# A change to a kernel

A Trainium2 kernel in raw Bass. Each change is traced through the code before it is run; then its result is given, and at the end why.

## The inputs

From the reference program:

~~~python
D_MODEL = 1024
BATCH = 1
SEQ = 1024
DEPTH = 1
DEC_BATCH = 8
DEC_SEQ = 4
PAST_LEN = 1024
PAGE_SIZE = 128
HEAD_DIM = 64
N_HEADS_A = D_MODEL // HEAD_DIM
D_ATTN = N_HEADS_A * HEAD_DIM
DILATED_BRANCHES = ((128, 1), (512, 4), (2048, 16))
MAX_WINDOW = max(w for w, _ in DILATED_BRANCHES)
BLK = 128
ATTN_SCALE = HEAD_DIM ** -0.5
N_BUCKETS = 32
MAX_EXACT = N_BUCKETS // 2
MAX_DISTANCE = MAX_WINDOW
SSM_HEAD_DIM = 64
N_HEADS_S = D_MODEL // SSM_HEAD_DIM
D_SSM = N_HEADS_S * SSM_HEAD_DIM
SSM_GROUPS = 2
D_STATE = 128
CONV_WIDTH = 4
CONV_DIM = D_SSM + 2 * SSM_GROUPS * D_STATE
SSD_CHUNK = 128
D_MIX = D_ATTN + D_SSM
D_IN_PROJ = 3 * D_ATTN + D_SSM + CONV_DIM + N_HEADS_S
D_FF = 4 * D_MODEL
EPS = 1e-6
kernel_name = 'hymba_dilated_ssd_decoder_step'
_drawn_inputs = setup_inputs
def setup_inputs(seed: int = 0) -> dict:
    key = jax.random.key(seed)
    ks = jax.random.split(key, 24)
    nrm = jax.random.normal
    win_buf = min(MAX_WINDOW, PAST_LEN)
    def gain(k, n):
        return 1.0 + 0.05 * nrm(k, (DEPTH, n), jnp.float32)
    dt0 = jnp.exp(jax.random.uniform(ks[12], (DEPTH, N_HEADS_S), jnp.float32, math.log(1e-3), math.log(1e-1)))
    return {
        'x_prompt': nrm(ks[0], (BATCH, SEQ, D_MODEL), jnp.float32),
        'x_sample': nrm(ks[1], (DEC_BATCH, DEC_SEQ, D_MODEL), jnp.float32),
        'cache_attn_k': nrm(ks[2], (DEPTH, DEC_BATCH, win_buf, N_HEADS_A, HEAD_DIM), jnp.float32),
        'cache_attn_v': nrm(ks[3], (DEPTH, DEC_BATCH, win_buf, N_HEADS_A, HEAD_DIM), jnp.float32),
        'state_conv': nrm(ks[4], (DEPTH, DEC_BATCH, CONV_WIDTH - 1, CONV_DIM), jnp.float32),
        'state_ssm': 0.1 * nrm(ks[5], (DEPTH, DEC_BATCH, N_HEADS_S, SSM_HEAD_DIM, D_STATE), jnp.float32),
        'norm_mix': gain(ks[6], D_MODEL),
        'w_in': nrm(ks[7], (DEPTH, D_MODEL, D_IN_PROJ), jnp.float32) * D_MODEL ** -0.5,
        'q_norm': gain(ks[8], HEAD_DIM),
        'k_norm': gain(ks[9], HEAD_DIM),
        'rel_bias': 0.5 * nrm(ks[10], (N_BUCKETS, N_HEADS_A), jnp.float32),
        'conv_w': nrm(ks[11], (DEPTH, CONV_WIDTH, CONV_DIM), jnp.float32) * CONV_WIDTH ** -0.5,
        'conv_b': 0.01 * nrm(ks[13], (DEPTH, CONV_DIM), jnp.float32),
        'dt_bias': dt0 + jnp.log(-jnp.expm1(-dt0)),
        'a_log': jnp.log(jax.random.uniform(ks[14], (DEPTH, N_HEADS_S), jnp.float32, 1.0, 16.0)),
        'd_skip': 1.0 + 0.1 * nrm(ks[15], (DEPTH, N_HEADS_S), jnp.float32),
        'ssm_norm': gain(ks[16], D_SSM),
        'w_out': nrm(ks[17], (DEPTH, D_MIX, D_MODEL), jnp.float32) * D_MIX ** -0.5,
        'norm_ffn': gain(ks[18], D_MODEL),
        'w_up': nrm(ks[19], (DEPTH, D_MODEL, D_FF), jnp.float32) * D_MODEL ** -0.5,
        'w_down': nrm(ks[20], (DEPTH, D_FF, D_MODEL), jnp.float32) * D_FF ** -0.5,
    }
def setup_inputs(seed=0):
    import zlib
    import numpy as np
    out = dict(_drawn_inputs(seed))
    spreads = {}
    factors = {'q_norm': 8.0, 'conv_b': 2.808}
    for name, (base, spread) in spreads.items():
        noise = np.random.default_rng([zlib.crc32(name.encode()), seed]).standard_normal(out[name].shape)
        drawn = base * np.exp(spread * noise) if base else spread * noise
        out[name] = jnp.asarray(drawn.astype(out[name].dtype))
    for name, factor in factors.items():
        out[name] = (out[name] * factor).astype(out[name].dtype)
    return out
~~~

## The kernel

This version passes the check below. Parts that the changes do not touch are left out, as marked.

~~~python
import math
from contextlib import ExitStack
from dataclasses import dataclass
import numpy as np
import concourse.bass as bass
from concourse import mybir
from concourse.alu_op_type import AluOpType as ALU
ACT = mybir.ActivationFunctionType
F32 = mybir.dt.float32
F32R = mybir.dt.float32r
AX = mybir.AxisListType.X
P = 128
D = 1024
KD = D // P
# ... lines 15 to 17 left out
NS = NB_DEC * T_DEC
# ... lines 19 to 22 left out
NH = D // HD
NPAIR = NH // 2
XBC = 1536
# ... lines 26 to 29 left out
QK_TILES, XBC_TILES, Z_TILES = 2 * KD, XBC // P, KD
# ... lines 31 to 62 left out
    same = rs[:, None] // T_DEC == s[None, :] // T_DEC
# ... lines 64 to 141 left out
class Ring:
    def __init__(self, kit, mem):
        def sb(n, d=F32):
            return mem.enter_context(kit.nc.sbuf_tensor(n, [P, 2, D], d))
# ... lines 146 to 182 left out
def project(kit, small, ring, x_hi, x_lo, x_rinv, neg_a):
# ... lines 184 to 188 left out
    with ExitStack() as mem:
        def sb(n, s, d=F32):
            return mem.enter_context(nc.sbuf_tensor(n, s, d))
# ... lines 192 to 220 left out
        dist_made, dist_copied, zeroed, q_scaled = (kit.sems(n) for n in ("dist_made", "dist_copied", "proj_zeroed",
# ... lines 222 to 233 left out
        with nc.Block() as block:
            @block.sync
            def _(sp):
# ... lines 237 to 245 left out
                def load_v(o):
                    if o == 0:
                        sp.wait_ge(dist_made, 1)
                    else:
                        sp.wait_ge(vw_split, V_PARTS * o)
                    w = KD * V_WIDTH[o]
                    sp.dma_start(v_raw[:, 0:w], dram["w_vdt"] if o == DT_GROUP else dram["w_v"][V_ORDER[o]]
                                 ).then_inc(vw_loaded, 16)
# ... lines 254 to 260 left out
                for n in range(2, NQ + 2):
# ... lines 262 to 266 left out
                    if n == 6:
                        load_v(0)
                    if n == 12:
                        load_v(1)
                store(NQ - 4)
                for n, (o, t) in enumerate(items):
                    s, rows, g = n % 3, rows_of(t), V_ORDER[o]
                    if t == 0 and o + 2 < VG:
                        load_v(o + 2)
# ... lines 276 to 286 left out
                sp.wait_ge(rows_dt_stored, 16 * (NPAIR + 1))
# ... lines 288 to 428 left out
            def _(act):
# ... lines 430 to 434 left out
                act.activation(head_one[:, 0:PAR_END], small[:], ACT.Copy)
                for k in range(KD):
                    act.wait_ge(x_loaded[min(k, 4 + k // 6)], 16)
                    act.activation(x_hi[:, k, :], x[:, k, :], ACT.Copy,
# ... lines 439 to 443 left out
                def evict(t):
# ... lines 445 to 447 left out
                    act.activation(grouped(raw[:, t % 3, :]), in_banks(acc[t % 2]), ACT.Copy).then_inc(evicted, 1)
# ... lines 449 to 459 left out
                def cast_high(t):
# ... lines 461 to 463 left out
                    act.activation(high[:], outs[:, t % 2, 0:SEQ], ACT.Copy).then_inc(highs_made, 1)
# ... lines 465 to 471 left out
                act.activation(head_one[:], kit.c(C_HEADONE, P), ACT.Copy)
# ... lines 473 to 490 left out
                def keep_v(n):
# ... lines 492 to 496 left out
                    act.activation(v_out[0:rows, s, :], v_bank(n)[0:rows, 0:VW], ACT.Copy,
                                   scale=rtok[0:rows, t:t + 1]).then_inc(v_copied, 1)
                act.wait_ge(x_inverted, 1)
                for n in range(len(items)):
# ... lines 501 to 505 left out
                    if n == 6:
                        skew(NPAIR - 1)
# ... lines 508 to 520 left out
            def _(dve):
                dve.memset(rel_aug[NBUCKET:NBUCKET + 1, :], 1.0).then_inc(ones_set, 1)
                dve.memset(rtok[:], 1.0).then_inc(zeroed, 1)
                dve.memset(dt_raw[:, NT, :], 0.0).then_inc(zeroed, 1)
# ... lines 525 to 540 left out
                dve.wait_ge(zeroed, 2)
# ... lines 542 to 569 left out
                def keep_dt(n):
# ... lines 571 to 573 left out
                    if t == 0:
                        dve.wait_ge(dt_loaded, 32)
                        dve.wait_ge(zeroed, 2)
# ... lines 577 to 593 left out
TICKS = 12
# ... lines 595 to 600 left out
def tick_table():
    score, piece = {}, {}
    for h in range(NH):
        for qt in sorted(range(NT), key=lambda q: RANK[q]):
            score.setdefault(TICKS * (h - 1) + SCORE_TICK[qt], []).append((h, qt))
        for i in range(TICKS):
            piece[TICKS * h + i] = (h, 0, i) if i < HALF else (h, 1, i - HALF)
    return score, piece
def weave(kit, block, opening, ring, x_hi, x_lo, x_rinv, neg_a):
# ... lines 610 to 612 left out
    NX, NZ, BASE = XBC_TILES, Z_TILES, QK_TILES
# ... lines 614 to 654 left out
    for n in busy:
# ... lines 656 to 658 left out
        busy[n] += 0.16 * (n - 1 in score) + 0.69 * (n in ends) + 0.7 * (n % TICKS == 9)
# ... lines 660 to 675 left out
    def stores(d):
        return 16 * (min(d, NX) + d) + 32 * max(d - ND + 1, 0)
    with ExitStack() as mem:
        def sb(n, s, d=F32):
            return mem.enter_context(nc.sbuf_tensor(n, s, d))
# ... lines 681 to 689 left out
        past_s = sb("conv_past", [P, XBC_TILES, NB_DEC * (WIDTH - 1)])
        taps = sb("conv_taps", [P, XBC_TILES, WIDTH + 1])
        tail = sb("conv_tail", [P, XBC_TILES, (NB_DEC + 1) * (WIDTH - 1)])
        half, th = sb("silu_half", [P, PRE]), sb("silu_tanh", [P, CONV])
# ... lines 694 to 699 left out
        qk_loaded, v_loaded, qk_cast, v_cast, v_split = (kit.sems(f"att_{n}") for n in (
            "qkloaded", "vloaded", "qkcast", "vcast", "vsplit"))
        (scored, biased, exped, inverted, normed, flipped, hi_kept, lo_kept, multiplied, o_split, o_kept) = (
            kit.sems(f"att_{n}") for n in ("scored", "biased", "exped", "inverted", "normed", "flipped", "hi", "lo",
                                           "multiplied", "osplit", "okept"))
        mix_stored = kit.sems("mix_stored", 2)
# ... lines 706 to 708 left out
        feat_stored, tail_stored = kit.sems("feat_stored"), kit.sems("tail_stored")
        woven = Woven(ring=ring, scored=scored, biased=biased, flipped=flipped, multiplied=multiplied, lo_kept=lo_kept,
                      o_split=o_split, o_kept=o_kept, evicted=evicted, feat_stored=feat_stored, mix_stored=mix_stored,
                      tail_stored=tail_stored, dense=BASE + ND, tiles=ND, xbc_stores=stores(NX), stores=stores(ND))
# ... lines 713 to 720 left out
        def _(sp):
# ... lines 722 to 732 left out
            def load_v(f):
                if f >= 1:
                    sp.wait_ge(v_split, 2 * f)
                sp.dma_start(v_raw[:], dram["v"][0:SEQ, f * P:(f + 1) * P].rearrange("(t p) c -> p t c", p=P)
                             ).then_inc(v_loaded, 16)
# ... lines 738 to 742 left out
            load_v(0)
            load_bias(1)
            for n in range(FIRST - 1, LAST + 1):
# ... lines 746 to 749 left out
                h = n // TICKS + 1
                if n == FIRST + 1:
                    load_qk(1)
                if n >= 0 and h < NH:
                    if n % TICKS == 1 and h + 1 < NH:
                        load_bias(h + 1)
                    if n % TICKS == 4 and h + 1 < NH:
                        load_qk(h + 1)
                    if n % TICKS == 10 and h % 2 == 1 and h + 1 < NH:
                        load_v((h + 1) // 2)
# ... lines 760 to 800 left out
        def _(pe):
# ... lines 802 to 831 left out
            def turn(n, h, g, b):
# ... lines 833 to 839 left out
                mm.then_inc(flipped, 1)
# ... lines 841 to 879 left out
        def _(dve):
            def add_out(h, g):
                dve.wait_ge(o_split, 2 * h + g + 1)
                if h >= 2 and g == 0:
                    dve.wait_ge(mix_stored[h % 2], 16 * (h // 2))
                elif h == 0 and g == 0:
                    dve.wait_ge(opening.rows_stored, 16)
                dve.tensor_tensor(oT[h % 2 * HD:(h % 2 + 1) * HD, g * 512:(g + 1) * 512], o_parts[:, 0, :],
                                  o_parts[:, 1, :], ALU.add).then_inc(o_kept, 1)
# ... lines 889 to 897 left out
            def bias_min(h, qt):
# ... lines 899 to 904 left out
                if before >= 0:
                    dve.wait_ge(flipped, TICKS * before + (qt if qt < HALF else HALF + qt) + 1)
# ... lines 907 to 911 left out
            def evict(d):
# ... lines 913 to 928 left out
                else:
                    dve.wait_ge(feat_stored, stores(d))
# ... lines 931 to 934 left out
            def convolve(d, t):
                w = taps[:, d, t:t + 1]
                if t == 0:
                    dve.wait_ge(evicted, 3 * (d + 1))
                    dve.wait_ge(padded, d + 3)
                    if d >= 1:
                        dve.wait_ge(feat_stored, stores(d))
# ... lines 942 to 958 left out
            def split_v(h):
                dve.wait_ge(v_cast, h + 1)
# ... lines 961 to 964 left out
            for n in range(FIRST - 1, END + 1):
# ... lines 966 to 977 left out
                h = n // TICKS + 1
                if n >= 0 and h < NH and n % TICKS == 9:
# ... lines 980 to 985 left out
        def _(act):
            def split_out(h, g):
                act.wait_ge(multiplied, TICKS * h + (HALF if g == 0 else TICKS))
                if 2 * h + g:
                    act.wait_ge(o_kept, 2 * h + g)
                act.activation(o_parts[:, 0, :], pv_ps[0:HD, :], ACT.Copy)
                act.activation(o_parts[:, 1, :], pv_ps[HD:P, :], ACT.Copy).then_inc(o_split, 1)
# ... lines 993 to 996 left out
            def keep_high(n, h, g, b):
                off = group_cols(g, b)
                act.wait_ge(flipped, n + 1)
                if n >= TURNED:
                    act.wait_ge(multiplied, n - TURNED + 1)
                act.activation(p_hi[:, n % TURNED, off:512], t_ps[n % 2][:, off:512], ACT.Copy).then_inc(hi_kept, 1)
            def cast_k(h):
# ... lines 1004 to 1006 left out
                act.activation(k_two[:], k_raw[:], ACT.Copy).then_inc(qk_cast, 1)
            def cast_q(h, rows):
                act.activation(q_high[rows, :], q_raw[0:HD, :], ACT.Copy).then_inc(qk_cast, 1)
            def cast_q_low(h):
                act.activation(q_low[0:HD, :], q_raw[HD:P, :], ACT.Copy).then_inc(qk_cast, 1)
            def cast_v(h):
                act.wait_ge(v_loaded, 16 * (h // 2 + 1))
                if h >= 2:
                    act.wait_ge(multiplied, TICKS * (h - 1))
                act.activation(v_two[:, h % 2, :, 0:HD], v_raw[:, :, h % 2 * HD:(h % 2 + 1) * HD],
                               ACT.Copy).then_inc(v_cast, 1)
            def store_out(h):
                act.wait_ge(o_kept, 2 * h + 2)
                act.dma_start(dram["mix"][h * HD:(h + 1) * HD, :], oT[h % 2 * HD:(h % 2 + 1) * HD, :]
                              ).then_inc(mix_stored[h % 2], 16)
# ... lines 1022 to 1035 left out
            def store_feat(d):
                if d < NX:
                    rows = dram["xbc"][d * P:(d + 1) * P, :]
                    act.wait_ge(activated, d + 1)
                    act.dma_start(rows[:, 0:SEQ], half[:, 0:SEQ]).then_inc(feat_stored, 16)
                    act.dma_start(rows[:, SEQ:NTOK].rearrange("p (b t) -> p b t", b=NB_DEC),
                                  sample(half)[:, :, 0:T_DEC]).then_inc(feat_stored, 16)
                else:
                    rows = dram["z"][(d - NX) * P:(d - NX + 1) * P, :]
                    for g, (c, w) in enumerate(GROUPS if d == ND - 1 else ((0, NTOK),)):
                        act.wait_ge(activated, d + g + 1)
                        act.dma_start(rows[:, c:c + w], half[:, c:c + w]).then_inc(feat_stored, 16)
# ... lines 1048 to 1052 left out
            act.activation(cum_t, pv_ps[:, 3 * P:4 * P], ACT.Copy).then_inc(opening.sums_kept, 1)
            act.wait_ge(opening.sums_kept, 1)
            act.dma_start(dram["cum_rows"], cum_t).then_inc(opening.rows_stored, 16)
            act.activation(opening.cum[:].rearrange("p n h -> p (n h)"), pv_ps[:, 0:P], ACT.Copy).then_inc(opening.sums_kept, 1)
            act.activation(opening.decays[:].rearrange("p s n h -> p (s n h)"), pv_ps[:, 0:3 * P],
                           ACT.Exp).then_inc(opening.sums_kept, 1)
            for n in range(FIRST - 1, END + 1):
# ... lines 1060 to 1067 left out
                h = n // TICKS + 1
                if n >= 0 and h < NH:
                    if n % TICKS == 1:
                        cast_k(h)
                        cast_q(h, slice(0, HD))
                    if n % TICKS == 2:
                        cast_q(h, slice(HD, P))
                    if n % TICKS == 3:
                        cast_q_low(h)
                    if n % TICKS == 8:
# ... lines 1078 to 1087 left out
    return woven
@dataclass
class Woven:
# ... lines 1091 to 1093 left out
    flipped: object
# ... lines 1095 to 1097 left out
    o_kept: object
    evicted: object
    feat_stored: object
    mix_stored: object
# ... lines 1102 to 1104 left out
    xbc_stores: int
    stores: int
class Opening:
    def __init__(self, kit, mem):
        def sb(n, s):
            return mem.enter_context(kit.nc.sbuf_tensor(n, s, F32))
# ... lines 1111 to 1116 left out
class Ahead:
    def __init__(self, kit, mem, sems):
        def sb(n, s):
            return mem.enter_context(kit.nc.sbuf_tensor(n, s, F32))
        self.w_raw, self.stage = sb("wo_raw", [P, 2, D]), sb("stage", [P, 3, NTOK])
        self.o_tok = sb("sa_otok", [P, WQ])
        self.xbc, self.zT, self.dt = sb("ss_xbc", [P, XBC_TILES, NS]), sb("ss_z", [P, KD, NS]), sb("ss_dt", [NS, NH])
# ... lines 1124 to 1130 left out
    def load(self, sp, dram):
        sp.dma_start(self.xbc[:], dram["xbc"][:, SEQ:NTOK].rearrange("(f p) t -> p f t", p=P)).then_inc(self.loaded, 16)
# ... lines 1133 to 1146 left out
def mixers(kit, block, opening, woven, ahead, skip, y_all, y_sums):
# ... lines 1148 to 1150 left out
    KB = NPAIR // KP
    VS = 3
    with ExitStack() as mem:
        def sb(n, s, d=F32):
            return mem.enter_context(nc.sbuf_tensor(n, s, d))
        def ps(n, w):
            return mem.enter_context(nc.psum_tensor(n, [P, w], F32))
        dt, cum, decays = opening.dt, opening.cum, opening.decays
        zT, b_tok = sb("ssd_z", [P, KD, P]), sb("ssd_btok", [P, 2 * P])
        q_all, bias, bias_new = sb("sa_q", [P, NPAIR, NS]), sb("sa_bias", [R, NKEYS]), sb("sa_biasnew", [R, T_DEC])
        low, den, rden = sb("sa_min", [R, 1]), sb("sa_den", [R, 1]), sb("sa_rden", [P, 1])
        xdt, xw, xbc_odd = sb("ssd_xdt", [P, D]), sb("ssd_xw", [P, D]), sb("ssd_xbc1", [P, XBC_TILES, P])
# ... lines 1163 to 1170 stand in the diff
        v_lo, v_hi = sb("sa_vlo", [P, VT, D], F32R), sb("sa_vhi", [P, VS, D], F32R)
        new_stack, state = sb("sa_vnew", [P, D], F32R), sb("ssd_state", [P, D])
        skipped, own = sb("ssd_skip", [P, KD, P]), sb("sa_own", [P, D])
        sq = skipped
        o_tok = ahead.o_tok
        x_ps, in_ps, off_ps = (ps(f"ssd_{n}", 512) for n in ("xturn", "in", "off"))
        s_ps = ps("sa_s", 1024)
        misc_ps, y_ps, t_ps = ps("ssd_misc", 512), ps("ssd_yturn", 512), ps("sa_t", 512)
        mixed = Mixed()
        loaded, rows_loaded = kit.sems("ssd_loaded", 2), kit.sems("ssd_rows", 2)
        z_loaded = kit.sems("ssd_zloaded")
        (zeroed, x_turned, bcb_made, x_kept, xdt_made, xw_made, btok_kept, cb_masked,
         seg_low, seg_exp, mix_made, in_made, off_made, y_scaled, y_summed, y_turned, skip_made, y_skipped,
         state_made, state_decayed, state_summed, gated, squared, sq_summed, normed, norm_kept, stored) = (
             kit.sems(f"ssd_{n}") for n in (
                 "zeroed", "xturned", "bcb", "xkept", "xdtdone", "xwdone", "btokkept",
# ... lines 1187 to 1190 left out
        common, new_loaded, q_loaded, placed, new_biased = (kit.sems(f"sa_{n}") for n in (
            "common", "newloaded", "qloaded", "placed", "newbias"))
        (k_used, biased, exped, inverted, spread, p_flipped, p_kept, p_split, v_cast, v_split, v_used, owned,
         gathered, o_kept) = (
# ... lines 1195 to 1199 left out
        mixed.normed, mixed.norm_kept, mixed.v_used, mixed.owned, mixed.o_kept = normed, norm_kept, v_used, owned, o_kept
# ... lines 1201 to 1207 left out
        def half(g):
            return slice(g * 512, (g + 1) * 512)
        @block.sync
        def _(sp):
            def load_chunk(n):
                j, cols = n % 2, slice(n * P, (n + 1) * P)
                if n >= 2:
                    sp.wait_ge(skip_made, n - 1)
                sp.dma_start(xbc[j][:], dram["xbc"][:, cols].rearrange("(f p) t -> p f t", p=P)).then_inc(loaded[j], 16)
# ... lines 1217 to 1221 left out
            def load_rows(n):
                if n >= 2:
                    sp.wait_ge(in_made, 2 * (n - 1))
                sp.dma_start(mixm[n % 2][:].rearrange("p h t -> p (h t)"),
                             dram["cum_rows"][n * NH:(n + 1) * NH, :].rearrange("h t -> (h t)").partition_broadcast(P)
                             ).then_inc(rows_loaded[n % 2], 16)
# ... lines 1228 to 1234 left out
            def load_v(b):
                for t in range(VT):
                    if b >= 1:
                        sp.wait_ge(v_used, VT * (b - 1) + t + 1)
                    sp.dma_start(v[:, t, :], dram["cache_v"][b][:, t * D:(t + 1) * D]).then_inc(v_loaded[t], 16)
            qk = dram["qk"].rearrange("(f p) t -> p f t", p=P)
            sp.wait_ge(woven.ring.split, 2 * woven.dense)
            sp.dma_start(q_all[:], qk[:, 0:NPAIR, SEQ:NTOK]).then_inc(q_loaded, 16)
            sp.wait_ge(woven.scored, NT * NH)
            for u in range(KB):
                sp.dma_start(kT[:, u, :, FAR + DENSE:],
                             qk[:, NPAIR + u * KP:NPAIR + (u + 1) * KP, SEQ:NTOK]).then_inc(q_loaded, 16)
            load_k(0)
            sp.wait_ge(kit.skewed, 16 * 2 * T_DEC)
# ... lines 1249 to 1267 stand in the diff
            for n in range(NC):
                if n >= 1 and n + 1 < NC:
                    load_rows(n + 1)
                if n + 1 < NC:
                    load_k(n + 1)
                if n:
                    load_z(n)
                if n + 1 < NC:
                    load_v(n + 1)
                if n + 2 < NC:
                    load_chunk(n + 2)
# ... lines 1279 to 1281 left out
            sp.dma_start(dram["ssm_p"], state[:]).then_inc(stored, 16)
            sp.wait_ge(stored, 16)
        @block.tensor
        def _(pe):
            def sample_scores(b, u):
# ... lines 1287 to 1293 left out
                for c, w in ((0, 512), (512, NKEYS - 512)):
                    for i in range(KP):
                        f = u * KP + i
                        mm = pe.matmul(s_ps[i * R:(i + 1) * R, c:c + w], q_diag[:, f, :], kT[:, u, i, c:c + w],
                                       start=(f < KP), stop=(f >= NPAIR - KP))
                mm.then_inc(k_used, 1)
            def sample_turn(b):
                pe.wait_ge(exped, 2 * b + 2)
                if b:
                    pe.wait_ge(o_kept, b)
                kit.settle(pe)
                for t in range(VT):
                    pe.transpose(t_ps[:, t * R:(t + 1) * R], probs[:, t * P:(t + 1) * P], kit.c(C_IDENT, R, R))
                pe.transpose(t_ps[0:3 * NS, VT * R:NKT * R], probs[:, VT * P:NKEYS + 2 * NS],
                             kit.c(C_IDENT, R, R)).then_inc(p_flipped, 1)
            def sample_values(b, t):
                u = VT * b + t
# ... lines 1311 to 1317 stand in the diff
                                     start=(t == 0), stop=(t == VT - 1))
                def high_by_low(c):
                    return pe.matmul(s_ps[0:R, c:c + 512], p_turned[:, t, 0:R], v_lo[:, t, c:c + 512],
                                     start=False, stop=False)
                first, second = (high_by_low, stacked) if t == VT - 1 else (stacked, high_by_low)
                for c in (0, 512):
                    first(c)
                for c in (0, 512):
                    mm = second(c)
                mm.then_inc(v_used, 1)
            def sample_new_values(b):
                for c in (0, 512):
                    pe.matmul(s_ps[0:R, c:c + 512], p_new[:], new_stack[:, c:c + 512], start=False, stop=False)
            def sample_gather(b):
                pe.wait_ge(owned, b + 1)
                for j in range(QUARTERS):
                    mm = pe.matmul(t_ps[j * NS:(j + 1) * NS, 0:WQ], kit.c(C_SEL + NS - (b + 1) * T_DEC, NS),
                                   own[:, j * WQ:(j + 1) * WQ], start=True, stop=True)
                mm.then_inc(gathered, 1)
            def turn_out():
                pe.wait_ge(o_kept, NB_DEC)
# ... lines 1339 to 1341 left out
            def turn_x(n, g):
# ... lines 1343 to 1346 left out
                for f in range(4):
                    mm = pe.transpose(x_ps[:, f * P:(f + 1) * P], xbc[n % 2][:, 4 * g + f, :], kit.c(C_IDENT, P))
# ... lines 1349 to 1357 left out
            def norm_sums(n):
                pe.wait_ge(sq_summed, 2 * (n + 1))
                pe.wait_ge(btok_kept, min(n + 3, NC))
                pe.wait_ge(cb_masked, min(n + 3, NC))
                for g in range(2):
                    mm = pe.matmul(misc_ps[:, g * P:(g + 1) * P], kit.c(C_ONES, P), sq[:, 4 * g, :],
                                   start=True, stop=True)
                mm.then_inc(normed, 1)
            def off(n, g):
                if g:
                    pe.wait_ge(y_scaled, 2 * n + 1)
# ... lines 1369 to 1376 stand in the diff
                    pe.wait_ge(state_summed, 2 * n + 1)
                else:
                    pe.wait_ge(y_scaled, 2 * n + 2)
                    pe.wait_ge(xw_made, n + 1)
                    pe.wait_ge(btok_kept, n + 1)
                pe.matmul(off_ps[:], b_tok[:, g * P:(g + 1) * P], xw[:, half(g)], start=True,
                          stop=True).then_inc(state_made, 1)
            def inner(n, g):
                if g == 0:
                    pe.wait_ge(x_kept, 2 * n + 2)
                if 2 * n + g:
# ... lines 1388 to 1394 left out
            def chunk_start(n):
# ... lines 1396 to 1403 left out
                for g in range(2):
                    pe.transpose(misc_ps[:, g * P:(g + 1) * P], xbc[j][:, KD + g, :], kit.c(C_IDENT, P))
                for g in range(2):
                    mm = pe.matmul(misc_ps[:, (2 + g) * P:(3 + g) * P], xbc[j][:, KD + g, :],
                                   xbc[j][:, KD + 2 + g, :], start=True, stop=True)
                mm.then_inc(bcb_made, 1)
            pe.wait_ge(woven.biased, NT * NH)
            for u in range(KB):
                sample_scores(0, u)
            pe.wait_ge(woven.lo_kept, TICKS * NH)
            pe.wait_ge(woven.evicted, 3 * woven.tiles)
            pe.wait_ge(woven.o_split, 2 * NH)
# ... lines 1416 to 1418 left out
            for n in range(NC):
# ... lines 1420 to 1433 left out
                sample_turn(n)
                inner(n, 1)
                sample_values(n, 0)
                if n + 1 < NC:
                    chunk_start(n + 1)
                else:
                    norm_sums(n - 1)
                sample_values(n, 1)
                if n + 1 < NC:
                    turn_x(n + 1, 0)
# ... lines 1444 to 1449 stand in the diff
                    if n:
                        norm_sums(n - 1)
                sample_values(n, 3)
                sample_values(n, 4)
            mixed.pe_tail = turn_y, sample_gather, turn_out, norm_sums
        @block.gpsimd
        def _(pool):
            def place(b):
                if b:
                    pool.wait_ge(k_used, KB * b)
                for h in range(2):
# ... lines 1461 to 1463 left out
                    cols = bass.AP(rows.tensor, rows.offset + h * T_DEC,
                                   [list(rows.ap[0]), [R + 2 * T_DEC, NPAIR], [1, T_DEC]])
# ... lines 1466 to 1474 left out
            def weigh_x(n):
                pool.wait_ge(x_kept, 2 * n + 2)
                if n:
                    pool.wait_ge(state_made, 2 * n)
                pool.tensor_tensor(heads(xw[:]), heads(xdt[:]), per_head(decays[:, 1, n, :]), ALU.mult).then_inc(xw_made, 1)
            def skip_x(n):
# ... lines 1481 to 1483 left out
                pool.tensor_tensor(skipped[:], xbc[n % 2][:, 0:KD, :],
# ... lines 1485 to 1490 left out
                pool.tensor_tensor(by_group[:, :, 0], by_group[:, :, 0], by_group[:, :, 1], ALU.add).then_inc(sq_summed, 1)
            pool.wait_ge(woven.scored, NT * NH)
            pool.memset(q_diag[:], 0.0).then_inc(zeroed, 1)
            pool.wait_ge(q_loaded, 16 * (KB + 1))
            pool.wait_ge(zeroed, 1)
            place(0)
            pool.wait_ge(common, 16)
            pool.tensor_copy(bias_new[:], bias[:, FAR + DENSE:NKEY]).then_inc(zeroed, 1)
            pool.wait_ge(zeroed, 2)
            pool.memset(bias[:, FAR + DENSE + T_DEC:NKEYS], -NEG).then_inc(zeroed, 1)
# ... lines 1501 to 1515 stand in the diff
                pool.wait_ge(off_made, 2 * n + 2)
                if n:
                    pool.wait_ge(state_summed, 2 * n)
                pool.tensor_tensor(heads(state[:]), heads(state[:]), per_head(decays[:, 2, n, :]),
                                   ALU.mult).then_inc(state_decayed, 1)
                if n + 1 < NC:
                    place(n + 1)
                    if n:
                        sum_squares(n - 1)
                    weigh_x(n + 1)
# ... lines 1526 to 1531 left out
        def _(act):
# ... lines 1533 to 1542 left out
            def keep_b(n):
# ... lines 1544 to 1546 left out
                act.activation(b_tok[:], misc_ps[:, 0:2 * P], ACT.Copy).then_inc(btok_kept, 1)
            def keep_probs(b):
# ... lines 1549 to 1551 left out
                act.activation(p_turned[:, :, 0:R], t_ps[:, 0:VT * R].rearrange("p (t r) -> p t r", t=VT),
                               ACT.Copy).then_inc(p_kept, 1)
                act.activation(p_new[0:3 * NS, :], t_ps[0:3 * NS, VT * R:NKT * R], ACT.Copy).then_inc(p_kept, 1)
            def spread_den(b):
                act.wait_ge(inverted, b + 1)
                act.activation(rden[R:P, :], rden[0:R, :], ACT.Copy).then_inc(spread, 1)
            def cast_v(b, t):
                u = VT * b + t
                act.wait_ge(v_loaded[t], 16 * (b + 1))
                if u >= VS:
                    act.wait_ge(v_used, u - VS + 1)
                act.activation(v_hi[:, u % VS, :], v[:, t, :], ACT.Copy).then_inc(v_cast, 1)
# ... lines 1564 to 1567 left out
                               scale=-1.0).then_inc(exped, 1)
                act.wait_ge(exped, 2 * b + 1)
                act.activation(probs[:, 0:NKEYS], probs[:, 0:NKEYS], ACT.Exp, bias=low[:], scale=-1.0,
                               accum_out=den[:]).then_inc(exped, 1)
            def square(n):
                act.wait_ge(gated, n + 1)
                if n:
                    act.wait_ge(normed, n)
                act.wait_ge(y_skipped, 2 * n + 2)
                act.activation(sq[:], y_all[:, :, n * P:(n + 1) * P], ACT.Square).then_inc(squared, 1)
            for q in range(4):
# ... lines 1579 to 1591 stand in the diff
                keep_probs(n)
                spread_den(n)
                if n + 1 < NC:
                    cast_v(n, 3)
                    keep_b(n + 1)
                    cast_v(n, 4)
                    for q in range(4):
                        segment(n + 1, q)
            mixed.act_tail = square, cast_v
        @block.vector
        def _(dve):
            def mix(n, q):
# ... lines 1604 to 1606 left out
                dve.tensor_tensor(m, m, cb[:, q // 2, :].unsqueeze(1).broadcast_to([P, 4, P]),
                                  ALU.mult).then_inc(mix_made, 1)
            def mask_cb(n):
# ... lines 1610 to 1612 left out
                dve.tensor_tensor(cb[:], misc_ps[:, 2 * P:4 * P].rearrange("p (g t) -> p g t", g=2),
# ... lines 1614 to 1617 left out
            def add_skip(n, g):
                dve.wait_ge(y_turned, 2 * n + g + 1)
                dve.wait_ge(skip_made, n + 1)
                dve.tensor_tensor(y_chunk(n, g), y_ps[:].rearrange("p (f t) -> p f t", f=4),
                                  skipped[:, 4 * g:4 * g + 4, :], ALU.add).then_inc(y_skipped, 1)
# ... lines 1623 to 1634 left out
            def scale_off(n, g):
# ... lines 1636 to 1638 left out
                dve.tensor_tensor(heads(y[n % 2][:, half(g)]), heads(off_ps[:]), per_head(decays[:, 0, n, 8 * g:8 * g + 8]),
                                  ALU.mult).then_inc(y_scaled, 1)
            def add_state(n, g):
                dve.wait_ge(state_made, 2 * n + g + 1)
                dve.wait_ge(state_decayed, n + 1)
                dve.tensor_tensor(state[:, half(g)], state[:, half(g)], off_ps[:], ALU.add).then_inc(state_summed, 1)
# ... lines 1645 to 1660 left out
                dve.wait_ge(biased, 2 * b + 1)
                dve.tensor_tensor_reduce(out=probs[:, 0:NKEYS], in0=s_ps[0:R, 0:NKEYS], in1=probs[:, 0:NKEYS], scale=1.0,
                                         scalar=3e38, op0=ALU.add, op1=ALU.min, accum_out=low[:]).then_inc(biased, 1)
            def invert(b):
                dve.wait_ge(exped, 2 * b + 2)
                dve.reciprocal(rden[0:R, :], den[:]).then_inc(inverted, 1)
            def split_probs(b):
                dve.wait_ge(p_kept, 2 * b + 2)
                dve.tensor_tensor(p_turned[:, :, R:2 * R], t_ps[:, 0:VT * R].rearrange("p (t r) -> p t r", t=VT),
                                  p_turned[:, :, 0:R].bitcast(F32), ALU.subtract).then_inc(p_split, 1)
                dve.tensor_tensor(p_new[2 * NS:3 * NS, :], t_ps[2 * NS:3 * NS, VT * R:NKT * R],
# ... lines 1672 to 1682 stand in the diff
                dve.wait_ge(v_used, VT * (b + 1))
                if b:
                    dve.wait_ge(gathered, b)
                dve.wait_ge(spread, b + 1)
                dve.scalar_tensor_tensor(out=own[:], in0=s_ps[:], scalar=rden[:], in1=kit.c(C_DIAG, D), op0=ALU.mult,
                                         op1=ALU.mult).then_inc(owned, 1)
            def keep_out(b):
                dve.wait_ge(gathered, b + 1)
                if b:
                    dve.wait_ge(o_kept, b)
# ... lines 1693 to 1699 stand in the diff
            mask_cb(0)
            scale_off(0, 0)
            mix(0, 0)
            scale_off(0, 1)
            for q in range(1, 4):
                mix(0, q)
            for n in range(NC):
# ... lines 1707 to 1715 stand in the diff
                    keep_out(n - 1)
                add_state(n, 0)
                if n:
                    gate(n - 1)
                invert(n)
                add_inner(n, 0)
                add_state(n, 1)
                if n == 0:
                    split_v(0, 0)
                split_probs(n)
# ... lines 1726 to 1744 left out
            mixed.dve_tail = keep_own, add_skip, gate, keep_out, keep_norm, split_v
    return mixed
def outward(kit, block, mixed, ahead, spent, neg_a, skip, gain, gain_ffn, h, y_sums):
# ... lines 1748 to 1757 left out
    with ExitStack() as mem:
        def sb(n, s, d=F32):
            return mem.enter_context(nc.sbuf_tensor(n, s, d))
        w_raw, stage, xbc, zT, dt = ahead.w_raw, ahead.stage, ahead.xbc, ahead.zT, ahead.dt
        with ExitStack() as early:
            def sb(n, s, d=F32):
                return early.enter_context(nc.sbuf_tensor(n, s, d))
            state = sb("ss_state", [P, 3, D])
            x_tok, xdt, xw = sb("ss_x", [P, WQ]), sb("ss_xdt", [P, WQ]), sb("ss_xw", [P, WQ])
        def sb(n, s, d=F32):
            return mem.enter_context(nc.sbuf_tensor(n, s, d))
# ... lines 1769 to 1777 left out
        with ExitStack() as early:
            def sb(n, s, d=F32):
                return early.enter_context(nc.sbuf_tensor(n, s, d))
            sq_s, b_tok, cb = sb("ys_sq", [P, KD, NS]), sb("ss_btok", [P, P]), sb("ss_cb", [P, NS])
# ... lines 1782 to 1785 left out
        with ExitStack() as early:
            in_ps, off_ps = (early.enter_context(nc.psum_tensor(f"ss_{n}", [P, D], F32)) for n in ("in", "off"))
# ... lines 1788 to 1803 left out
        (dta_made, x_turned, bc_made, sums_made, kept, cb_masked, steps_made, seg_made, seg_exp, mix_made, xdt_made,
         xw_made, in_made, in_kept, zeroed, owned, off_made, off_summed, state_made, total_made, total_exp, decayed,
# ... lines 1806 to 1874 left out
        def _(sp):
# ... lines 1876 to 1887 left out
            def load_state(b):
                if b >= 3:
                    sp.wait_ge(state_stored[b % 3], 16 * (b // 3))
                sp.dma_start(state[:, b % 3, :], dram["state_in"][b]).then_inc(state_loaded[b % 3], 16)
# ... lines 1892 to 1937 left out
        def _(pe):
# ... lines 1939 to 1953 left out
            def carried(b):
# ... lines 1955 to 1958 left out
                for j in range(QUARTERS):
                    mm = pe.matmul(off_ps[quarter(j), 0:WQ], c_own[:, b % 2, j // 2, :],
                                   state[:, b % 3, j * WQ:(j + 1) * WQ], start=(b == 0), stop=(b == NB_DEC - 1))
# ... lines 1962 to 1991 left out
            pe.wait_ge(mixed.o_kept, NB_DEC)
            pe.wait_ge(mixed.norm_kept, mixed.chunks)
            pe.wait_ge(loaded, 112)
            for half in range(2):
                for j in range(QUARTERS):
                    mm = pe.matmul(in_ps[quarter(j), half * P:(half + 1) * P], xbc[:, 2 * j + half, :], kit.c(C_IDENT, P),
# ... lines 1998 to 2000 left out
            for j in range(QUARTERS):
                pe.matmul(misc_ps[quarter(j), 0:P], xbc[:, KD + j // 2, :], kit.c(C_IDENT, P), start=True, stop=True)
            for j in range(QUARTERS):
                mm = pe.matmul(misc_ps[quarter(j), P:P + NS], xbc[:, KD + j // 2, :], xbc[:, KD + 2 + j // 2, :],
# ... lines 2005 to 2007 left out
            for s, m in enumerate((C_UPPER_S, C_LOWER_S)):
                for j in range(QUARTERS):
                    mm = pe.matmul(off_ps[quarter(j), 512 + s * HQ:512 + (s + 1) * HQ], kit.c(m, NS, NS),
# ... lines 2011 to 2013 left out
            for j in range(QUARTERS):
                mm = pe.matmul(off_ps[quarter(j), 0:HQ * NS], kit.c(C_LOWER_S, NS, NS),
# ... lines 2016 to 2124 left out
        def _(act):
            def cast_a(k):
                act.wait_ge(a_loaded[k % 3], 16 * (k // 3 + 1))
                act.activation(m_hi[:, k, 0:SEQ], stage[:, k % 3, 0:SEQ], ACT.Copy).then_inc(a_hi_made, 1)
# ... lines 2129 to 2145 left out
            for half in range(2):
                act.activation(m_hi[:, half:KD:2, SEQ:NTOK], out_turned(half), ACT.Copy).then_inc(as_made, 1)
# ... lines 2148 to 2150 left out
            act.activation(x_tok[:], in_ps[:, 0:WQ], ACT.Copy).then_inc(kept, 1)
            act.wait_ge(sums_made, 1)
            act.activation(decays[:].rearrange("p s h -> p (s h)"), off_ps[:, 512:512 + 2 * HQ], ACT.Exp).then_inc(kept, 1)
            act.wait_ge(seg_made, 1)
            act.activation(mixm[:].rearrange("p h t -> p (h t)"), off_ps[:, 0:HQ * NS], ACT.Exp).then_inc(seg_exp, 1)
            act.wait_ge(bc_made, 1)
            act.activation(b_tok[:], misc_ps[:, 0:P], ACT.Copy).then_inc(kept, 1)
# ... lines 2158 to 2161 left out
            for b in range(NB_DEC):
                act.wait_ge(updated, b + 1)
                act.dma_start(dram["ssm_s"][b], state[:, b % 3, :]).then_inc(state_stored[b % 3], 16)
            def cast_b(k):
                act.wait_ge(a_used, k + 1)
                act.wait_ge(y_scaled, k + 1)
                act.activation(m_hi[:, k, 0:SEQ], h[:, k, 0:SEQ], ACT.Copy).then_inc(b_hi_made, 1)
# ... lines 2169 to 2176 left out
            act.activation(m_hi[:, :, SEQ:NTOK], yT, ACT.Copy).then_inc(ys_hi, 1)
# ... lines 2178 to 2184 left out
            def cast_x(k):
                act.wait_ge(b_used, k + 1)
                act.activation(m_hi[:, k, :], h[:, k, :], ACT.Copy, scale=gain_ffn[:, k:k + 1]).then_inc(x_hi_made, 1)
# ... lines 2188 to 2198 left out
            with act.Fori(0, NFC) as i:
                for f in range(FT):
# ... lines 2201 to 2208 left out
                    act.activation(r_hi[:, f, :], r_sq[:, j, :], ACT.Copy).then_inc(r_hi_made[j], 1)
# ... lines 2210 to 2216 left out
        def _(dve):
# ... lines 2218 to 2234 left out
            def own_rows(b):
# ... lines 2236 to 2239 left out
                dve.tensor_tensor(c_own[:, b % 2], xbc[:, KD + 2:KD + 4, :],
# ... lines 2241 to 2243 left out
            def decay(b):
                dve.wait_ge(total_exp, 1)
                dve.wait_ge(off_made, b + 1)
                dve.tensor_tensor(heads(state[:, b % 3, :]), heads(state[:, b % 3, :]), per_head(total[:, b, :], P),
                                  ALU.mult).then_inc(decayed, 1)
            def update(b):
                dve.wait_ge(state_made, 2 * (b + 1))
                dve.wait_ge(decayed, b + 1)
                dve.tensor_tensor(state[:, b % 3, :], state[:, b % 3, :], in_ps[:], ALU.add).then_inc(updated, 1)
# ... lines 2253 to 2261 left out
            keep_own, add_skip, gate, keep_out, keep_norm, split_v = mixed.dve_tail
# ... lines 2263 to 2268 left out
            add_skip(last, 0)
            keep_own(last)
            split_a(2)
            add_skip(last, 1)
# ... lines 2273 to 2294 left out
            dve.tensor_tensor(cb[:], misc_ps[:, P:P + NS], kit.c(C_UPPER_S, NS), ALU.mult).then_inc(cb_masked, 1)
            dve.wait_ge(cb_masked, 1)
            dve.wait_ge(seg_exp, 1)
            dve.tensor_tensor(mixm[:], mixm[:], cb[:].unsqueeze(1).broadcast_to([P, HQ, NS]), ALU.mult).then_inc(mix_made, 1)
# ... lines 2299 to 2302 left out
            for q in range(KD - 1, QS):
                if q % KD == KD - 1 and q < QS - 1:
                    evict(q // KD)
                if q == KD:
                    dve.wait_ge(in_made, 1)
                    dve.tensor_copy(y[:], in_ps[:, 0:WQ]).then_inc(in_kept, 1)
                    dve.tensor_tensor(skipped[:], xbc[:, 0:KD, :], skip[:].unsqueeze(2).broadcast_to([P, KD, NS]),
# ... lines 2310 to 2321 left out
                if q == max(STATE_AT):
                    dve.wait_ge(off_made, NB_DEC)
                    dve.wait_ge(in_made, 1)
                    dve.tensor_tensor(quarter_heads(xdt[:]), quarter_heads(off_ps[:, 0:WQ]), per_head(decays[:, 0, :], P, HD, HQ),
# ... lines 2326 to 2412 left out
def build(nc, dram):
    with ExitStack() as stack:
        kit = Kit(nc, stack, dram)
        small = stack.enter_context(nc.sbuf_tensor("params", [P, PAR_END], F32))
        neg_a = stack.enter_context(nc.sbuf_tensor("neg_a", [P, NH], F32))
# ... lines 2418 to 2421 left out
        with ExitStack() as mem:
            x_hi = mem.enter_context(nc.sbuf_tensor("u_hi", [P, KD, NTOK], F32R))
            x_lo = mem.enter_context(nc.sbuf_tensor("u_lo", [P, KD, NTOK], F32R))
            x_rinv = mem.enter_context(nc.sbuf_tensor("x_rinv", [P, NTOK], F32))
# ... lines 2426 to 2430 left out
            woven = weave(kit, block, start_of_scan, ring, x_hi, x_lo, x_rinv, neg_a)
# ... lines 2432 to 2436 left out
        mixed = mixers(kit, block, start_of_scan, woven, ahead, skip, h, y_sums)
# ... lines 2438 to 2447 left out
def lay_out(a):
    f = {k: np.asarray(v) for k, v in a.items()}
    w_in = f["w_in"][0]
    q, k, v, z, xbc, dt = np.split(w_in, [D, 2 * D, 3 * D, 4 * D, 4 * D + XBC], axis=1)
# ... lines 2452 to 2465 left out
    out = {
        "x": x.T,
        "w_feat": tiles(np.concatenate([q, k, xbc, z], axis=1), P, P),
        "w_v": w_v.reshape(VG, P, KD * VW), "w_vdt": w_vdt.reshape(P, KD * (VW + NH)),
        "conv_taps": taps.reshape(WIDTH + 1, XBC_TILES, P).transpose(2, 1, 0),
        "conv_past": f["state_conv"][0].reshape(NB_DEC * (WIDTH - 1), XBC_TILES, P).transpose(2, 1, 0),
        "dt_bias": f["dt_bias"].reshape(NH), "a_log": f["a_log"].reshape(NH), "rel_bias": f["rel_bias"],
        "params": params,
        "cache_k": ck.reshape(NB_DEC, FAR + DENSE, NPAIR, P).transpose(0, 3, 2, 1).reshape(NB_DEC, P, -1),
# ... lines 2475 to 2482 left out
_OUTS = {"y": (D, NTOK), "qk": (2 * D, NTOK), "v": (NTOK, D), "conv_tail": (P, XBC_TILES * 27),
         "ssm_p": (NSTATE, D), "ssm_s": (NB_DEC, NSTATE, D)}
_SCRATCH = {"xbc": (XBC, NTOK), "z": (D, NTOK), "dt": (NPAD, NH), "mix": (D, SEQ), "table": (NH, LLEN), "bias_rows": (NH * P, SEQ),
            "bias_sample": (NH * T_DEC, NKEY), "qk_low": (2 * D, SEQ), "cum_rows": (NT * NH, P), "part": (D, NTOK)}
def kernel(**inputs):
# ... lines 2488 to 2502 left out
    conv = tail.reshape(P, XBC_TILES, (NB_DEC + 1) * (WIDTH - 1)).transpose(2, 1, 0).reshape(NB_DEC + 1, WIDTH - 1, XBC)
# ... lines 2504 to 2516 left out
~~~

## The check

Each version is built for the chip and then run in the instruction-level simulator with its race detector on. The run must end, and the outputs must be finite and agree with the reference within bounds. A version can fail by a data race, a semaphore race, a deadlock, NaN or inf, wrong values, a read of memory that it has not written, or a refusal by the build. The simulator fills memory that was never written with NaN and refuses most reads of bytes that still belong to an earlier tile.

## Change 1, to the kernel above

~~~diff
--- before.py
+++ after.py
@@ -1163,8 +1163,8 @@
         p_new, p_turned = sb("sa_pnew", [P, R], F32R), sb("sa_pT", [P, VT, 2 * R], F32R)
         probs, _ = sb("sa_p", [R, NKEYS + 2 * NS]), sb("sa_gap", [P, 152])
         kT, q_diag = sb("sa_k", [P, KB, KP, NKEYS]), sb("sa_qdiag", [P, NPAIR, R])
-        mixm_even, xbc_even = sb("ssd_m0", [P, NH, P]), sb("ssd_xbc0", [P, XBC_TILES, P])
-        y_even, cb, y_odd, mixm_odd = sb("ssd_y0", [P, D]), sb("ssd_cb", [P, 2, P]), sb("ssd_y1", [P, D]), sb("ssd_m1", [P, NH, P])
+        y_even, cb, mixm_even = sb("ssd_y0", [P, D]), sb("ssd_cb", [P, 2, P]), sb("ssd_m0", [P, NH, P])
+        xbc_even, y_odd, mixm_odd = sb("ssd_xbc0", [P, XBC_TILES, P]), sb("ssd_y1", [P, D]), sb("ssd_m1", [P, NH, P])
         mixm, xbc, y = (mixm_even, mixm_odd), (xbc_even, xbc_odd), (y_even, y_odd)
         with nc.sbuf_tensor("sa_v", [P, VT, D], F32) as v:
             pass
@@ -1249,19 +1249,19 @@
             sp.dma_start(bias[:, 0:NKEY], dram["bias_sample"]).then_inc(common, 16)
             sp.wait_ge(opening.rows_stored, 16)
             sp.wait_ge(woven.biased, NT * NH)
+            sp.wait_ge(woven.flipped, TICKS * NH)
+            sp.wait_ge(woven.feat_stored, woven.xbc_stores)
+            load_chunk(0)
             sp.wait_ge(woven.multiplied, TICKS * NH)
             load_rows(0)
+            load_v(0)
+            load_rows(1)
             sp.wait_ge(woven.ring.made, woven.dense)
-            sp.wait_ge(woven.feat_stored, woven.xbc_stores)
-            load_chunk(0)
-            sp.wait_ge(woven.o_kept, 2 * NH)
-            load_v(0)
+            load_chunk(1)
             sp.wait_ge(woven.feat_stored, woven.stores)
             for i in range(3):
                 sp.dma_start(own[i * NS:(i + 1) * NS, :], dram["v"][SEQ:NTOK, :]).then_inc(new_loaded, 16)
             load_z(0)
-            load_rows(1)
-            load_chunk(1)
             sp.wait_ge(woven.tail_stored, 16)
             for j in range(2):
                 sp.wait_ge(woven.mix_stored[j], 16 * NPAIR)
@@ -1311,7 +1311,7 @@
                 if t == 0:
                     pe.wait_ge(p_kept, 2 * b + 2)
                     pe.wait_ge(p_split, 2 * b + 2)
-                pe.wait_ge(v_cast, 1 + u + 1)
+                pe.wait_ge(v_cast, u + 1 if u < VS else u + 2)
                 pe.wait_ge(v_split, 1 + u + 1)
                 def stacked(c):
                     return pe.matmul(s_ps[:, c:c + 512], p_turned[:, t, :], v_hi[:, u % VS, c:c + 512],
@@ -1369,8 +1369,9 @@
                 elif n:
                     pe.wait_ge(state_summed, 2 * n)
                 else:
-                    pe.wait_ge(zeroed, 6)
-                pe.matmul(off_ps[:], xbc[n % 2][:, KD + 2 + g, :], state[:, half(g)], start=True,
+                    pe.wait_ge(zeroed, 5)
+                held = state if n else y_odd
+                pe.matmul(off_ps[:], xbc[n % 2][:, KD + 2 + g, :], held[:, half(g)], start=True,
                           stop=True).then_inc(off_made, 1)
             def states(n, g):
                 if g:
@@ -1444,6 +1445,8 @@
                 else:
                     turn_y(n, 0)
                 sample_values(n, 2)
+                if n == 0:
+                    pe.wait_ge(zeroed, 7)
                 sample_new_values(n)
                 if n + 1 < NC:
                     turn_x(n + 1, 1)
@@ -1501,15 +1504,20 @@
             pool.wait_ge(zeroed, 3)
             new_bias(0)
             pool.wait_ge(woven.multiplied, TICKS * NH)
+            pool.memset(y_odd[:], 0.0).then_inc(zeroed, 1)
             pool.wait_ge(woven.ring.made, woven.dense)
+            pool.wait_ge(zeroed, 4)
+            pool.memset(p_new[3 * NS:P, :].bitcast(F32), 0.0).then_inc(zeroed, 1)
+            pool.wait_ge(zeroed, 5)
+            weigh_x(0)
             pool.wait_ge(woven.tail_stored, 16)
             pool.wait_ge(woven.feat_stored, woven.stores)
+            for j in range(2):
+                pool.wait_ge(woven.mix_stored[j], 16 * NPAIR)
             pool.memset(state[:], 0.0).then_inc(zeroed, 1)
-            pool.wait_ge(zeroed, 4)
+            pool.wait_ge(zeroed, 6)
             pool.memset(new_stack[3 * NS:P, :].bitcast(F32), 0.0).then_inc(zeroed, 1)
-            pool.memset(p_new[3 * NS:P, :].bitcast(F32), 0.0).then_inc(zeroed, 1)
-            pool.wait_ge(zeroed, 6)
-            weigh_x(0)
+            pool.wait_ge(zeroed, 7)
             for n in range(NC):
                 if n:
                     new_bias(n)
@@ -1579,13 +1587,15 @@
                 segment(0, q)
             keep_b(0)
             exponent(0)
-            act.wait_ge(new_loaded, 48)
+            act.wait_ge(woven.o_kept, 2 * NH)
             for j in range(2):
                 act.wait_ge(woven.mix_stored[j], 16 * NPAIR)
-            act.activation(new_stack[0:3 * NS, :], own[0:3 * NS, :], ACT.Copy).then_inc(v_cast, 1)
             for n in range(NC):
                 for t in range(VS):
                     cast_v(n, t)
+                if n == 0:
+                    act.wait_ge(new_loaded, 48)
+                    act.activation(new_stack[0:3 * NS, :], own[0:3 * NS, :], ACT.Copy).then_inc(v_cast, 1)
                 if n:
                     exponent(n)
                     square(n - 1)
@@ -1672,11 +1682,11 @@
                                   p_new[2 * NS:3 * NS, :].bitcast(F32), ALU.subtract).then_inc(p_split, 1)
             def split_v(b, t):
                 u = VT * b + t
-                dve.wait_ge(v_cast, 1 + u + 1)
+                dve.wait_ge(v_cast, u + 1 if u < VS else u + 2)
                 dve.tensor_tensor(v_lo[:, t, :], v[:, t, :], v_hi[:, u % VS, :].bitcast(F32),
                                   ALU.subtract).then_inc(v_split, 1)
             def split_new():
-                dve.wait_ge(v_cast, 1)
+                dve.wait_ge(v_cast, VS + 1)
                 dve.tensor_tensor(new_stack[NS:2 * NS, :], own[NS:2 * NS, :], new_stack[NS:2 * NS, :].bitcast(F32),
                                   ALU.subtract).then_inc(v_split, 1)
             def keep_own(b):
@@ -1693,7 +1703,6 @@
                     dve.tensor_tensor(o_tok[:], o_tok[:], t_ps[:, 0:WQ], ALU.add).then_inc(o_kept, 1)
                 else:
                     dve.tensor_copy(o_tok[:], t_ps[:, 0:WQ]).then_inc(o_kept, 1)
-            dve.wait_ge(woven.feat_stored, woven.stores)
             softmax_min(0)
             weigh(0, 0)
             weigh(0, 1)
@@ -1707,9 +1716,9 @@
                 if n:
                     mix(n, 2)
                     scale_off(n, 1)
+                    add_skip(n - 1, 0)
                     mix(n, 3)
                     split_v(n, 0)
-                    add_skip(n - 1, 0)
                     split_v(n, 1)
                     add_skip(n - 1, 1)
                     softmax_min(n)
~~~

### Trace

1. The hunks in order.
 - Allocation: `y_even`, `cb`, `mixm_even`, `xbc_even` are reordered. `y_odd`, `mixm_odd` and later names keep their places.
 - SP: `load_chunk(0)`, `load_v(0)`, `load_rows(1)` and `load_chunk(1)` move earlier. A `flipped` wait is added, and the `o_kept` wait leaves SP.
 - PE: new `v_cast` target in `sample_values`. `off` reads `y_odd` for n = 0 and waits `zeroed` 5. A `zeroed` 7 wait precedes `sample_new_values(0)`.
 - Pool: `y_odd` is zeroed, the `zeroed` order is renumbered, `weigh_x(0)` moves earlier, and `state` waits on `mix_stored`.
 - ACT: waits `o_kept`. The `new_stack` cast moves behind three `cast_v`.
 - DVE: matching `v_cast` targets, the `feat_stored` wait dropped, and `add_skip(n - 1, 0)` placed before `mix(n, 3)`.

2. Layout. Sizes per partition are `mixm` 16*128*4 = 8192, `xbc` 12*128*4 = 6144, `y` 4096 and `cb` 1024. Before, relative to the end of `q_diag`: `mixm_even` 0-8192, `xbc_even` 8192-14336, `y_even` 14336-18432, `cb` to 19456. After: `y_even` 0-4096, `cb` 4096-5120, `mixm_even` 5120-13312, `xbc_even` 13312-19456. Both sums are 19456, so `y_odd`, `mixm_odd`, `sa_v`, `v_hi`, `new_stack`, `state` and `own` do not move, and no space is added.

3. `zeroed` values. `q_diag` gives 1, the `bias_new` copy 2, the `bias` memset 3, `y_odd` 4, `p_new` 5, `state` 6, `new_stack` 7. Each is preceded by a wait for the previous value, so every target names one increment.
 - `off(0, g)` waits 5, and `y_odd` is 4, so the zeros have landed. `held` is [P, 1024] F32, as `state` is, so the matmul stays legal and yields the same zero product.
 - Is `y_odd` overwritten while PE still reads it? The writer is `scale_off(1, g)`, whose result comes from `off_ps` of chunk 1, a later PE product. PE matmuls complete in program order, as the Trainium skill's TensorE page states. The wait inside `scale_off` is left out.

4. `state` is zeroed at 6. Its first reader is now the pool's multiply by `decays[:, 2, 0, :]`, behind `pool.wait_ge(zeroed, 7)`. `add_state(0, g)` waits `state_decayed` 1, and `off(1, g)` waits `state_summed` 2. No read meets an unwritten `state`.

5. `new_stack` rows 96-127 are written at `zeroed` 7, and `sample_new_values(0)` waits 7. Rows 0-95 come from ACT as the fourth `v_cast`. `split_new` waits `VS + 1` = 4 and raises `v_split`. Before the new values PE passes `sample_values(0, 2)`, which waits `v_split` 4. That covers `split_new` if it is among the first four splits; its call is left out, but its place on DVE is unchanged.

6. `v_cast` numbering. ACT casts u = 0, 1, 2 (values 1, 2, 3), then `new_stack` (4), then u = 3 (5) and u = 4 (6). Targets are u + 1 for u < 3, else u + 2: 1, 2, 3, 5, 6. For u = 5 the target is 7, and the cast is the seventh. At u = 39 it is 41. All agree on PE and DVE, and the tail's `split_v` uses the same function.

7. Could ACT block at `new_loaded` 48? SP issues the `own` loads after `feat_stored` reaches `woven.stores`, whose DMAs ACT issued in its earlier program. Nothing there waits for a mixers cast. `keep_own(0)` overwrites `own` only after `v_used` 5, which needs `v_cast` 6, past ACT's read of `own`; DVE's own read precedes it through `v_split`. No cycle appears.

8. `weigh_x(0)` moves before pool's store waits and needs `x_kept` 2. Chunk 0 is requested by SP without any event of pool's mixers program, and `new_bias(0)`, which `softmax_min(0)` needs through `new_biased`, is earlier on pool. `off(0, g)` needs only `zeroed` 5, issued before `weigh_x(0)`. Pool cannot stall itself here.

9. DVE reorder, for n = 1: `add_skip(0, 0)` waits `y_turned` 1 and `skip_made` 1 before `mix(1, 3)` is issued. Might PE need `mix(1, 3)` before turning y? In both versions `add_skip(0, 1)` precedes `softmax_min(1)`, and `sample_turn(1)` needs `exped` 4 from that minimum. Hence both turns lie on PE before `sample_turn(1)`. `inner(1, 1)`, the user of the last quarters, follows `sample_turn(1)`. `states(1, 0)` wants `y_scaled` 4, and `scale_off(1, 1)` still comes first. `inner(1, 0)` is the one whose `mix_made` target is left out; by its half it would need quarters 0 and 1. For n = 7 the order is alike.

10. DRAM reads. `load_chunk(0)` and `load_chunk(1)` read `dram["xbc"]` after `feat_stored` reaches stores(12) = 16 * 24 = 384, if ND exceeds NX by the z tiles as `store_feat` shows. Can a later tile's increments meet that wait? `convolve(d, 0)` waits `feat_stored` at `stores(d)` before the next tile, so earlier stores have landed in full. `load_rows(1)` follows `rows_stored`. Each slot has its own semaphore for chunks and rows.

11. Old tenants of reused bytes. `xw`, `xbc_odd` and `p_new` lie before `kT`, and their writers still wait `woven.ring.made` at `woven.dense`. `xdt` is written after `x_turned`, behind all earlier PE work. The DVE wait removed before `softmax_min(0)` was for all feature stores; the buffers DVE writes first (`probs`, `xdt`, `cb`) are reached only after PE products that follow the weave's PE program.

12. `load_chunk(0)` now enters 13312-19456 after `flipped` and the xbc stores, without `multiplied`. `load_v(0)` enters unmoved `sa_v` after `multiplied` but without `o_kept`. `load_rows(1)` and the `y_odd` memset likewise come after `multiplied`, before all z stores. Do these bytes hold `p_hi`, `o_parts`, `oT` or `silu_half`? The attention allocations (lines 681 to 689) are left out, so the overlap cannot be computed. `sa_v` was already loaded before the z stores, so it holds no z `half`. The conv buffers follow the attention allocations. The `o_kept` wait moved to ACT, before `v_hi` is written; there the `mix_stored` waits also imply it, since `store_out(15)` waits `o_kept` 32. The missing guard on `sa_v` against `o_parts` stays a possible, not shown, race.

13. Weighing. Counts, deadlock and initialization close. The riskiest new access is `load_v(0)` into `sa_v` before `o_kept`, next to `load_chunk(0)` before `multiplied`. No printed line places an old live tenant there, and the swap puts each buffer behind a chosen weave semaphore (`flipped`, `multiplied`). `sp.wait_ge(woven.multiplied, TICKS * NH)` is the line that orders `load_v(0)` after the last PE products. The forecast is a pass, with a data race as the main alternative.

Verdict before the run: it passes the check (chance of passing: 64 in 100).

### Result

The version passed the check. It also gave the right result on a Trainium2 chip.

## Why change 1 passed

A near version failed with a data race:

~~~text
RaceCondition: Serialization hazard (Pool instruction with Q7 core 6 writing SBUF partitions 96-111 then Pool instruction with Q7 core 0 writing SBUF partitions 96-111): the earlier instruction is Pool instruction #344 and engine Pool is only synchronized with Pool instructions through #343 when the current instruction issues; two Q7 cores both reading, or both writing, the same 16 SBUF partitions at the same time can corrupt data and hang the Pool engine (seen on trn2 hardware). Make the Pool engine wait for the earlier instruction's completion before it issues the current one.
Earlier instruction:
[cut]
~~~

From that version to this one:

~~~diff
--- before.py
+++ after.py
@@ -1312,5 +1312,5 @@
                     pe.wait_ge(p_kept, 2 * b + 2)
                     pe.wait_ge(p_split, 2 * b + 2)
-                pe.wait_ge(v_cast, 1 + u + 1)
+                pe.wait_ge(v_cast, u + 1 if u < VS else u + 2)
                 pe.wait_ge(v_split, 1 + u + 1)
                 def stacked(c):
@@ -1507,4 +1507,5 @@
             pool.memset(y_odd[:], 0.0).then_inc(zeroed, 1)
             pool.wait_ge(woven.ring.made, woven.dense)
+            pool.wait_ge(zeroed, 4)
             pool.memset(p_new[3 * NS:P, :].bitcast(F32), 0.0).then_inc(zeroed, 1)
             pool.wait_ge(zeroed, 5)
@@ -1515,4 +1516,5 @@
                 pool.wait_ge(woven.mix_stored[j], 16 * NPAIR)
             pool.memset(state[:], 0.0).then_inc(zeroed, 1)
+            pool.wait_ge(zeroed, 6)
             pool.memset(new_stack[3 * NS:P, :].bitcast(F32), 0.0).then_inc(zeroed, 1)
             pool.wait_ge(zeroed, 7)
~~~

The easiest place to break is the Pool run of memsets. `y_odd` and `state` start at partition 0, so core 6 serves 96-111. `p_new[3 * NS:P, :]` and `new_stack[3 * NS:P, :]` start at 3 * 32 = 96, so core 0 serves 96-111. The buffers differ, but the partitions are the same.

The GPSIMD page of the Trainium skill says consecutive Pool instructions are no barrier between the cores. The deciding rule, that two cores writing the same 16 partitions can corrupt data and hang the engine, comes from the message.

The near version lacked `pool.wait_ge(zeroed, 4)` between `y_odd` and `p_new`, and `pool.wait_ge(zeroed, 6)` between `state` and `new_stack`. Its wait on `woven.ring.made` was no completion signal of the memset. The message names core 6 then core 0 on 96-111 and an unawaited earlier instruction. It names no buffer: likely `y_odd` then `p_new`, the first such pair. The PE `v_cast` line differs too, but the near version's target only makes PE wait for one more cast where u < VS; it orders no Pool instruction. Restoring one wait alone is not run.

This version has both waits, and `pool.wait_ge(zeroed, 5)` and `pool.wait_ge(zeroed, 7)` cover the return to operands starting at 0. In the kernel before the change, `pool.wait_ge(zeroed, 4)` already separated `state` from `new_stack`; `new_stack` and `p_new` both start at 96.

The trace in hindsight. Step 3 came nearest: it listed every memset behind a wait for the previous value, but read these only as counting and never met the Q7 rule. Step 13 put the main risk at `load_v(0)` instead.

Step 3, "`off(0, g)` waits 5", step 4, "`off(1, g)` waits `state_summed` 2", and step 8, "needs only `zeroed` 5", hold for g = 0 alone; g = 1 takes `pe.wait_ge(y_scaled, 2 * n + 1)`, so 1 for n = 0 and 3 for n = 1.

Step 10 cites `convolve(d, 0)` for the next tile, but its `taps` hold only the `XBC_TILES` tiles; the tile after them is a z tile, and the printed wait that fits it is `dve.wait_ge(feat_stored, stores(d))` in `evict`.

Steps 5, 8, 9, 11 and 12 leaned on left-out lines. Step 12's possible `sa_v` race was not reported by the simulator for this version, and its chip run gave the right result.

To carry over. When memsets on Pool are added or reordered, list each operand's start partition and partition range; where neighbours start differently and overlap in partitions, check that Pool waits for the earlier one's completion before it issues the later one, even if the buffers are different.
